# A change to a kernel

A Trainium2 kernel in raw Bass. Each change is traced through the code before it is run; then its result is given, and at the end why.

## The inputs

From the reference program:

~~~python
D_MODEL = 1024
BATCH = 1
SEQ = 512
DEPTH = 1
GLA_HEADS = 4
GLA_QK = D_MODEL // 2
GLA_V = D_MODEL
GLA_DK = GLA_QK // GLA_HEADS
GLA_DV = GLA_V // GLA_HEADS
GLA_LOWRANK = 16
GLA_LOGIT_NORM = 16.0
HGRN_EXPAND = 128
HGRN_HEADS = D_MODEL // HGRN_EXPAND
HGRN_K = D_MODEL
HGRN_V = D_MODEL
HGRN_DV = HGRN_V // HGRN_HEADS
D_FF = ((8 * D_MODEL // 3 + 255) // 256) * 256
CONV_W = 3
CHUNK = 64
EPS = 1e-6
IN_SIZES = (GLA_QK, GLA_QK, GLA_V, GLA_V, GLA_LOWRANK,
            HGRN_K, HGRN_K, HGRN_V, HGRN_V, D_MODEL, D_MODEL)
D_IN = sum(IN_SIZES)
kernel_name = "hybrid_gla_hgrn2_convffn_adaln"
_drawn_inputs = setup_inputs
def setup_inputs(seed: int = 0) -> dict:
    key = jax.random.key(seed)
    ks = jax.random.split(key, 20)
    def nrm(k, shape, scale):
        return jax.random.normal(k, shape, jnp.float32) * scale
    return {
        "x": nrm(ks[0], (BATCH, SEQ, D_MODEL), 1.0),
        "c": nrm(ks[1], (BATCH, D_MODEL), 1.0),
        "w_ada": nrm(ks[2], (DEPTH, D_MODEL, 6 * D_MODEL), 0.5 * D_MODEL ** -0.5),
        "b_ada": nrm(ks[3], (DEPTH, 6 * D_MODEL), 0.02),
        "norm_mix_w": 1.0 + nrm(ks[4], (DEPTH, D_MODEL), 0.02),
        "w_in": nrm(ks[5], (DEPTH, D_MODEL, D_IN), D_MODEL ** -0.5),
        "w_gk2": nrm(ks[6], (DEPTH, GLA_LOWRANK, GLA_QK), GLA_LOWRANK ** -0.5),
        "b_gk2": nrm(ks[7], (DEPTH, GLA_QK), 0.1),
        "gla_norm_w": 1.0 + nrm(ks[8], (DEPTH, GLA_DV), 0.02),
        "hgrn_lb": nrm(ks[9], (DEPTH + 1, HGRN_K), 0.1),
        "hgrn_norm_w": 1.0 + nrm(ks[10], (DEPTH, HGRN_DV), 0.02),
        "w_out": nrm(ks[11], (DEPTH, D_MODEL, D_MODEL), D_MODEL ** -0.5),
        "norm_ffn_w": 1.0 + nrm(ks[12], (DEPTH, D_MODEL), 0.02),
        "w_up": nrm(ks[13], (DEPTH, D_MODEL, 2 * D_FF), D_MODEL ** -0.5),
        "conv_w": nrm(ks[14], (DEPTH, CONV_W, 2 * D_FF), CONV_W ** -0.5),
        "conv_b": nrm(ks[15], (DEPTH, 2 * D_FF), 0.02),
        "w_down": nrm(ks[16], (DEPTH, D_FF, D_MODEL), D_FF ** -0.5),
        "final_norm_w": 1.0 + nrm(ks[17], (D_MODEL,), 0.02),
    }
def setup_inputs(seed=0):
    import zlib
    import numpy as np
    out = dict(_drawn_inputs(seed))
    spreads = {}
    factors = {'b_ada': 2.736,
     'norm_mix_w': 8.0,
     'w_gk2': 2.728,
     'b_gk2': 8.0,
     'gla_norm_w': 27.145,
     'hgrn_lb': 8.0,
     'hgrn_norm_w': 22.985,
     'norm_ffn_w': 22.748,
     'conv_b': 21.99,
     'final_norm_w': 8.503}
    for name, (base, spread) in spreads.items():
        noise = np.random.default_rng([zlib.crc32(name.encode()), seed]).standard_normal(out[name].shape)
        drawn = base * np.exp(spread * noise) if base else spread * noise
        out[name] = __import__('jax').numpy.asarray(drawn.astype(out[name].dtype))
    for name, factor in factors.items():
        out[name] = (out[name] * factor).astype(out[name].dtype)
    return out
~~~

## The kernel

This version passes the check below. Parts that the changes do not touch are left out, as marked.

~~~python
from contextlib import ExitStack
import concourse.bass as bass
from concourse import mybir
F32 = mybir.dt.float32
F32R = mybir.dt.float32r
BF16 = mybir.dt.bfloat16
U32 = mybir.dt.uint32
ALU = mybir.AluOpType
ACT = mybir.ActivationFunctionType
P = 128
D = 1024
T = 512
KT = D // P
TT = T // P
CHUNK = 64
NCH = T // CHUNK
GROUPS = 4
D_FF = 2816
FT = D_FF // P
GLA_QK, GLA_V, LOWRANK = 512, 1024, 16
GLA_DV = GLA_V // GROUPS
HGRN_DV = 128
LOGIT_NORM = 16.0
SCALE2 = 1.0 / 128
EPS = 1e-6
GQ, GK, GV, GG = 0, GLA_QK, 2 * GLA_QK, 2 * GLA_QK + GLA_V
GLR = GG + GLA_V
HQ = GLR + LOWRANK
HF, HI, HG, MA, MB = (HQ + i * D for i in range(1, 6))
UNITS = [(GV, 256), (GV + P, 256), (HI, 256), (HI + P, 256), (GQ, P), (GK, P),
# ... lines 31 to 33 left out
NU = len(UNITS)
U_MIX = 1
U_OUT = U_MIX + GROUPS * NU
U_UP = U_OUT + KT
U_DOWN = U_UP + 2 * FT
U_END = U_DOWN + FT
RING, RAW = 6, 3
AHEAD = 4
BY_DVE = (8, 9, 10, 12, 14, 16)
B_PROJ, B_MISC, B_STATE, B_O = 0, 2, 4, 6
V_BANKS = (1, 0, 4, 5)
OUT_BANKS = (0, 1, 4, 5)
MISC_Z = 2
MISC_T = (2, 3, 2)
MISC_S = (3, 2, 3)
MISC_SS = (3, 2, 3)
V_BADA, V_NMIX, V_NFFN, V_CONVB, V_LB, V_BGK = 0, 48, 56, 64, 108, 124
V_TAP0, V_TAP1, V_C, V_GNW, V_HNW, V_TAP2 = 128, 172, 216, 224, 226, 256
def slot(u):
    return (u + 5) % RING
def raw_slot(u):
    return (u + 2) % RAW
def raw_count(u):
    return u // RAW + 1
def taken_counts(n):
    if n in BY_DVE:
        return True, BY_DVE.index(n) + 1
    return False, len([m for m in range(n + 1) if m not in BY_DVE])
N_DVE = len(BY_DVE)
N_ACT = NU - N_DVE
def build(nc, x, c, w_ada, b_ada, norm_mix_w, w_in, w_gk2, b_gk2, gla_norm_w, hgrn_lb, hgrn_norm_w,
          w_out, norm_ffn_w, w_up, conv_w, conv_b, w_down, final_norm_w, out):
    ctx = ExitStack()
    with ctx:
        def sem(name):
            return ctx.enter_context(nc.semaphore(name))
        def sbuf(stack):
            def alloc(name, shape, dt=F32):
                return stack.enter_context(nc.sbuf_tensor(name, shape, dt))
            return alloc
        sb = sbuf(ctx)
# ... lines 75 to 77 left out
        h_hi = sb("h_hi", [P, KT, T], F32R)
        h_lo = sb("h_lo", [P, KT, T], F32R)
        vecs = sb("vecs", [P, 3 * P])
        ada = sb("ada", [P, 48])
# ... lines 82 to 86 left out
        a_mix = cols[:, 10:18]
# ... lines 88 to 90 left out
        ssq, rst = cols[:, 45:49], cols[:, 49:53]
        qscale = cols[:, 53:54]
        frs = cols[:, 54:58]
        fss = sb("fss", [P, 2 * TT])
        lbt = sb("lbt", [P, 5, KT])
        init = ExitStack()
        si = sbuf(init)
        rows = si("rows", [P, 3, P])
        x_tok = si("x_tok", [P, TT, D])
        x_sq = si("x_sq", [P, TT, D])
        xT = si("xT", [P, KT, T])
        ada_w0 = si("ada_w0", [P, KT, D])
        ada_acc0 = si("ada_acc0", [P, 2, D])
        h_tmp = si("h_tmp", [P, 2, T])
        rb = si("rb", [P, T])
        init.close()
        mix = ExitStack()
        sm = sbuf(mix)
# ... lines 109 to 128 left out
        sq = sm("sq", [P, 2, T])
        oe = sm("oe", [P, 2, T])
        rn = sm("rn", [P, T])
        lrT = sm("lrT", [LOWRANK, T])
        gk2 = sm("gk2", [32 + LOWRANK, T])
        scan_mask = sm("scan_mask", [P, T], BF16)
        causal = sm("causal", [P, P])
        mix.close()
        sf = sbuf(ctx)
        prod = sf("prod", [P, FT, T])
# ... lines 139 to 145 left out
        xT_dram = nc.dram_tensor("xT_saved_dram", [P, KT, T], F32, kind="Internal").ap()
        ps = ctx.enter_context(nc.psum_tensor("ps", [P, 8, T], F32))
# ... lines 148 to 155 left out
        xT_out = sem("xT_out")
# ... lines 157 to 160 left out
        mask_made = sem("mask_made")
# ... lines 162 to 166 left out
        xT_made_act = sem("xT_made_act")
        xT_made_dve = sem("xT_made_dve")
        rdiag_made = sem("rdiag_made")
        rb_done = sem("rb_done")
        rb_made = sem("rb_made")
        ada0_used = sem("ada0_used")
        ada0_summed = sem("ada0_summed")
        ada0_made = sem("ada0_made")
        ada_summed = sem("ada_summed")
        h_tmp_made = sem("h_tmp_made")
        h_hi_made = sem("h_hi_made")
        h_lo_made = sem("h_lo_made")
        hi_made = sem("hi_made")
        lo_made = sem("lo_made")
        proj_done = sem("proj_done")
        taken_act = sem("taken_act")
# ... lines 183 to 185 left out
        gk2_made = sem("gk2_made")
        z_done = sem("z_done")
# ... lines 188 to 208 left out
        ss_taken = sem("ss_taken")
# ... lines 210 to 243 left out
        def unit_view(w):
            return w[0].rearrange("(k p) c -> p k c", p=P)
        win_v, wout_v, wup_v, wada_v = map(unit_view, (w_in, w_out, w_up, w_ada))
        wdown_v = w_down[0].rearrange("(f p) n -> f p n", p=P)
        def prod_wait(eng, g, n):
            m = n - 2
            gg = g
            if m < 0:
                m, gg = m + NU, g - 1
            dve, k = taken_counts(m)
            if dve:
                eng.wait_ge(taken_dve, gg * N_DVE + k)
            else:
                eng.wait_ge(taken_act, gg * N_ACT + k + 1)
        block = ctx.enter_context(nc.Block())
        @block.sync
        def _(sp):
            sp.wait_ge(rows_zero, 1)
            def row(dst, src, n):
                sp.dma_start(rows[dst % P:dst % P + n, dst // P, :], src).then_inc(rows_in, 16)
# ... lines 264 to 274 left out
            def ada0_load(q, k):
                if q:
                    sp.wait_ge(ada0_used, k + 1)
                sp.dma_start(ada_w0[:, k].rearrange("p (a d) -> p a d", a=2),
                             wada_v[:, k, 0:2 * D].rearrange("p (a d) -> p a d", a=2)[:, :, q * T:(q + 1) * T]
                             ).then_inc(ada0_in[k], 16)
            def first_load(u):
                if u >= RAW:
                    sp.wait_ge(lo_made, u - RAW + 1)
                c0 = UNITS[u - U_MIX][0] if u else GLR
                sp.dma_start(raw[:, raw_slot(u)], win_v[:, :, c0:c0 + P]).then_inc(raw_in[raw_slot(u)], 16)
            for k in range(KT):
                ada0_load(0, k)
                if k in (3, 5, 7):
                    first_load((k - 3) // 2)
            first_load(3)
            first_load(4)
            for k in range(KT):
                ada0_load(1, k)
            sp.wait_ge(xT_made_act, KT // 2)
            sp.wait_ge(xT_made_dve, KT // 2)
            sp.dma_start(xT_dram, xT[:]).then_inc(xT_out, 16)
            def load(u, src, free):
                sp.wait_ge(lo_made, free)
                sp.dma_start(raw[:, raw_slot(u)], src).then_inc(raw_in[raw_slot(u)], 16)
            def group_loads(g, first):
                for n in range(NU):
                    c0, step = UNITS[n]
# ... lines 303 to 339 left out
            for t in range(TT):
                for half in range(2):
                    sp.wait_ge(fin_made, 2 * t + half + 1)
                    d = slice(half * T, (half + 1) * T)
                    sp.dma_start(out[0, t * P:(t + 1) * P, d], hres_tok[:, t, d]).then_inc(out_done, 16)
            sp.wait_ge(out_done, 16 * 2 * TT)
        @block.gpsimd
        def _(pool):
            pool.memset(ones[:], 1.0).then_inc(const_made, 1)
            pool.memset(ident[:], 0.0).then_inc(const_made, 1)
            pool.wait_ge(const_made, 2)
            pool.affine_select(out=ident[:], in_=ident[:], compare_op=ALU.not_equal, fill=1.0, base=0,
                               pattern=[[-1, P]], channel_multiplier=1).then_inc(const_made, 1)
            pool.wait_ge(xT_out, 16)
            pool.wait_ge(proj_done, 1)
            pool.dma_start(gk2[32:32 + LOWRANK, :], w_gk2[0]).then_inc(gk2_in, 16)
            pool.memset(scan_mask[:], 1.0).then_inc(mask_made, 1)
            pool.memset(causal[:], 1.0).then_inc(mask_made, 1)
            pool.wait_ge(mask_made, 2)
            pool.memset(scan_mask[:].rearrange("p (c t) -> p c t", t=CHUNK)[:, :, 0:1], 0.0).then_inc(mask_made, 1)
            pool.affine_select(out=causal[:], in_=causal[:], compare_op=ALU.is_ge, fill=0.0, base=0,
                               pattern=[[1, P]], channel_multiplier=-1).then_inc(mask_made, 1)
            pool.wait_ge(mask_made, 4)
            pool.memset(causal[0:CHUNK, CHUNK:P], 0.0).then_inc(mask_made, 1)
            pool.memset(sT[:], 0.0).then_inc(mask_made, 1)
            def times_q(g, h, q):
                s = h % 2
                pool.wait_ge(exp_made, g * 15 + 5 * h + 4)
                pool.tensor_tensor(qs[:, s], qs[:, s], q, ALU.mult).then_inc(qq_made, 1)
                pool.wait_ge(exp_made, g * 15 + 5 * h + 5)
                pool.tensor_tensor(qe[:, s], qe[:, s], q, ALU.mult).then_inc(qq_made, 1)
            def gate_mul(g, w):
                pool.wait_ge(taken_dve, g * N_DVE + taken_counts(10 + 2 * w)[1])
                pool.wait_ge(taken_act, g * N_ACT + taken_counts(11 + 2 * w)[1] + 1)
                pool.tensor_tensor(gate[:, w], gate[:, w], gmul[:], ALU.mult).then_inc(gated, 1)
            def gated_y(g, w):
                pool.wait_ge(gated, g * 4 + w + 1)
                pool.wait_ge(normed, g * 4 + w + 1)
                pool.tensor_tensor(gate[:, w], gate[:, w], oe[:, w % 2], ALU.mult).then_inc(y_made, 1)
            def merge(g, w):
                pool.wait_ge(y_made, g * 4 + w + 1)
                pool.tensor_tensor(merged[:, bass.ds(g * 2 + (w - 2), 1), :].rearrange("p a t -> p (a t)"),
                                   gate[:, w - 2], gate[:, w], ALU.add).then_inc(merged_made, 1)
# ... lines 383 to 411 left out
        def _(act):
            def split_hi(u, count, free):
                act.wait_ge(raw_in[raw_slot(u)], count)
                if free is not None:
                    act.wait_ge(proj_done, free)
                act.activation(w_hi[:, slot(u)].rearrange("p k c -> p (k c)"),
                               raw[:, raw_slot(u)].rearrange("p k c -> p (k c)"), ACT.Copy).then_inc(hi_made, 1)
            def split_hi_g(g, n):
                u = U_MIX + n
                free = u - 5
                if 6 <= n < 10:
                    free = U_MIX + 4
                split_hi(u, (g * (NU // RAW) + raw_count(u)) * 16, g * NU + free)
            act.dma_start(x_tok[:], x[0].rearrange("(t p) d -> p t d", p=P)).then_inc(x_in, 16)
            act.wait_ge(cols_made, 3)
            act.activation(cols[:, 62:63], one_c, ACT.Sigmoid).then_inc(start_act, 1)
            act.wait_ge(vecs_made, 3)
            act.activation(c_act, vecs[:, V_C:V_C + 8], ACT.Sigmoid).then_inc(start_act, 1)
            act.wait_ge(x_in, 16)
            for t in range(TT):
                act.activation(x_sq[:, t], x_tok[:, t], ACT.Square, accum_out=ssq[:, t:t + 1]).then_inc(start_act, 1)
            for k in range(0, KT, 2):
                act.wait_ge(x_turned, k + 1)
                act.activation(xT[:, k], ps[:, 2 + k % 4], ACT.Copy).then_inc(xT_made_act, 1)
            act.wait_ge(start_dve, 8)
            act.activation(rst[:, :], rst[:, :], ACT.Sqrt).then_inc(start_act, 1)
            for u in range(U_MIX + AHEAD):
                split_hi(u, 16 * raw_count(u), None)
            for k in range(KT):
                act.wait_ge(ada0_made, 2 + 2 * (k // 4))
                act.wait_ge(h_tmp_made, k + 1)
                act.activation(h_hi[:, k], h_tmp[:, k % 2], ACT.Identity, bias=ada[:, k:k + 1]).then_inc(h_hi_made, 1)
            act.wait_ge(start_dve, 3)
            act.activation(lbt[:, 1:3].rearrange("p a k -> p (a k)"), lbt[:, 1:3].rearrange("p a k -> p (a k)"),
                           ACT.Exp).then_inc(start_act, 1)
            act.wait_ge(proj_done, 1)
            act.wait_ge(xT_out, 16)
            act.activation(lrT[:, :], ps[0:LOWRANK, B_MISC], ACT.Copy).then_inc(taken_act, 1)
            def exps(g, h, inv):
                s = h % 2
                act.wait_ge(d_made, g * 6 + 2 * h + 2)
                if h == 2:
                    act.wait_ge(o_done, g * 4 + 2)
                act.activation(kp[:, s], d_last[:, s], ACT.Exp, scale=-inv).then_inc(exp_made, 1)
                act.activation(decay[:, h], bcum[:, s, CHUNK - 1::CHUNK], ACT.Exp, scale=inv).then_inc(exp_made, 1)
                act.activation(ks[:, s], d_ref[:, s], ACT.Exp, scale=-inv).then_inc(exp_made, 1)
                act.activation(qs[:, s], d_ref[:, s], ACT.Exp, scale=inv).then_inc(exp_made, 1)
                act.activation(qe[:, s], bcum[:, s], ACT.Exp, scale=inv).then_inc(exp_made, 1)
            def take_kT(g, h, u_free):
                act.wait_ge(turned, g * 3 + h + 1)
                act.wait_ge(u_done, g * 4 + u_free)
                act.activation(kT[:].rearrange("p t c -> p (t c)"), ps[:, MISC_T[h]], ACT.Copy).then_inc(kT_made, 1)
            def take_o(g, w, nw):
                act.wait_ge(o_done, g * 4 + w + 1)
                act.wait_ge(y_made, g * 4 + max(w - 1, 0))
                act.wait_ge(ss_done, g * 3 + w // 2)
                act.activation(sq[:, w % 2], ps[:, B_O + w % 2], ACT.Square).then_inc(sq_made, 1)
                act.activation(oe[:, w % 2], ps[:, B_O + w % 2], ACT.Copy, scale=nw).then_inc(o_taken, 1)
            def root(g, i, bank, dv):
                act.wait_ge(ss_done, g * 3 + i + 1)
                act.wait_ge(normed, g * 4 + (0, 2, 3)[i])
                act.activation(rn[:], ps[:, bank], ACT.Ln, bias=eps_c, scale=SCALE2 / dv).then_inc(ss_taken, 1)
                act.wait_ge(ss_taken, g * 3 + i + 1)
                act.activation(rn[:], rn[:], ACT.Exp, scale=-0.5).then_inc(rn_made, 1)
            def group(g, first):
                for n in range(NU):
                    if n in (0, 1) or n >= 5:
                        split_hi_g(g, n + AHEAD)
                    if n == 4:
                        for m in (6, 7, 8):
# ... lines 482 to 484 left out
                    if n == 11:
                        exps(g, 2, 1.0)
                    act.wait_ge(proj_done, g * NU + n + 2)
                    bank = ps[:, V_BANKS[n] if first and n < 4 else B_PROJ + (U_MIX + n) % 2]
                    if n < 4:
                        act.activation(v[:, n], bank, ACT.Copy).then_inc(taken_act, 1)
                    if n == 4:
                        act.wait_ge(qq_made, g * 6)
                        act.activation(qry[:, 1], bank, ACT.Copy).then_inc(taken_act, 1)
                    if n == 5:
                        act.activation(key[:, 1], bank, ACT.Copy).then_inc(taken_act, 1)
# ... lines 496 to 551 left out
            def split_u(u):
                split_hi(u, 16 * raw_count(u), u - 5)
# ... lines 554 to 579 left out
            def conv_unit(r, m):
                u = U_UP + m
                if not (isinstance(r, int) and m < 2):
                    split_hi(u + AHEAD, (r * 2 + raw_count(u + AHEAD)) * 16, r * 6 + u + AHEAD - 5)
                ch = r * 3 + (m // 2) + (m % 2) * FT
                act.wait_ge(proj_done, r * 6 + u + 1)
                act.activation(conv[:, m], ps[:, m], ACT.Identity, bias=vecs[:, bass.ds(ch + V_CONVB, 1)],
                               scale=vecs[:, bass.ds(ch + V_TAP2, 1)]).then_inc(conv_a, 1)
            def silu_unit(r, m):
                act.wait_ge(conv_made, r * 6 + m + 1)
                act.activation(conv[:, m], conv[:, m], ACT.Silu).then_inc(gate_made, 1)
# ... lines 591 to 610 left out
            def prod_hi(r, f, free):
                act.wait_ge(prod_made, r * 6 + f + 1)
                act.wait_ge(proj_done, free)
                act.activation(h_hi[:, f % 6], prod[:, bass.ds(r * 6 + f, 1), :].rearrange("p a t -> p (a t)"),
                               ACT.Copy).then_inc(p_hi_made, 1)
# ... lines 616 to 631 left out
        def _(dve):
            def split_lo(u, count):
                dve.wait_ge(hi_made, count)
                dve.tensor_tensor(w_lo[:, slot(u)].rearrange("p k c -> p (k c)"),
                                  raw[:, raw_slot(u)].rearrange("p k c -> p (k c)"),
                                  w_hi[:, slot(u)].rearrange("p k c -> p (k c)").bitcast(F32),
                                  ALU.subtract).then_inc(lo_made, 1)
# ... lines 639 to 657 left out
            def ada0_rows(q, k):
                dve.wait_ge(ada0_in[k], 16 * (q + 1))
                if k == 0:
                    ins = dve.tensor_scalar(ada_acc0[:, q], ada_w0[:, 0], c_act[:, 0:1], None, ALU.mult)
                else:
                    dve.wait_ge(ada0_used, q * KT + k)
                    ins = dve.scalar_tensor_tensor(out=ada_acc0[:, q], in0=ada_w0[:, k], scalar=c_act[:, k:k + 1],
                                                   in1=ada_acc0[:, q], op0=ALU.mult, op1=ALU.add)
                ins.then_inc(ada0_used, 1)
            def ada0_finish(q):
                def half(ap):
                    return ap.rearrange("p (a b) -> p a b", b=8)[:, :, 4 * q:4 * q + 4]
                dve.wait_ge(ada0_summed, q + 1)
                dve.tensor_tensor(half(ada[:, 0:16]), ps[:, 7, 8 * q:8 * q + 8].rearrange("p (a b) -> p a b", b=4),
                                  half(vecs[:, V_BADA:V_BADA + 16]), ALU.add).then_inc(ada0_made, 1)
                dve.wait_ge(ada0_made, 2 * q + 1)
                dve.scalar_tensor_tensor(out=a_mix[:, 4 * q:4 * q + 4], in0=ada[:, 8 + 4 * q:12 + 4 * q], scalar=1.0,
                                         in1=vecs[:, V_NMIX + 4 * q:V_NMIX + 4 * q + 4],
                                         op0=ALU.add, op1=ALU.mult).then_inc(ada0_made, 1)
                dve.wait_ge(ada0_made, 2 * q + 2)
            def h_scaled(k):
                if k >= 2:
                    dve.wait_ge(h_lo_made, k - 1)
                dve.scalar_tensor_tensor(out=h_tmp[:, k % 2], in0=xT[:, k], scalar=a_mix[:, k:k + 1], in1=rb[:],
                                         op0=ALU.mult, op1=ALU.mult).then_inc(h_tmp_made, 1)
            def h_rest(k):
                dve.wait_ge(h_tmp_made, k + 1)
                dve.wait_ge(h_hi_made, k + 1)
                dve.scalar_tensor_tensor(out=h_lo[:, k], in0=h_tmp[:, k % 2], scalar=ada[:, k:k + 1],
                                         in1=h_hi[:, k].bitcast(F32), op0=ALU.add, op1=ALU.subtract
                                         ).then_inc(h_lo_made, 1)
            for k in range(KT):
                ada0_rows(0, k)
                if k < 4:
                    j = 2 * k + 1
                    dve.wait_ge(x_turned, j + 1)
                    dve.tensor_copy(xT[:, j], ps[:, 2 + j % 4]).then_inc(xT_made_dve, 1)
                if k == 3:
                    dve.wait_ge(start_act, 6)
                    dve.tensor_scalar(rst, ssq, 1.0 / D, EPS, ALU.mult, ALU.add).then_inc(start_dve, 1)
                    dve.wait_ge(start_dve, 7)
                    dve.reciprocal(rst, rst).then_inc(start_dve, 1)
                if k == 5:
                    split_lo(0, 1)
                if k == 6:
                    dve.wait_ge(start_act, 7)
                    for t in range(TT):
                        dve.tensor_scalar(h_tmp[:, 1, t * P:(t + 1) * P], ident[:], rst[:, t:t + 1], None,
                                          ALU.mult).then_inc(rdiag_made, 1)
            split_lo(1, 2)
            split_lo(2, 3)
            dve.wait_ge(rb_done, 1)
            dve.tensor_copy(rb[:], ps[:, 6]).then_inc(rb_made, 1)
            split_lo(3, 4)
            split_lo(4, 5)
            dve.wait_ge(rb_made, 1)
            dve.wait_ge(xT_made_act, KT // 2)
            dve.wait_ge(xT_made_dve, KT // 2)
            ada0_finish(0)
            rows_after = (0, 2, 2, 4)
            done = 0
            h_scaled(0)
            for k in range(4):
                if k < 3:
                    h_scaled(k + 1)
                h_rest(k)
                for _ in range(rows_after[k]):
                    ada0_rows(1, done)
                    done += 1
            ada0_finish(1)
            h_scaled(4)
            for k in range(4, KT):
                if k < KT - 1:
                    h_scaled(k + 1)
                h_rest(k)
            dve.wait_ge(start_act, 8)
            dve.tensor_tensor(lbt[:, 3], lbt[:, 1], lbt[:, 2], ALU.add).then_inc(start_dve, 1)
            dve.wait_ge(start_dve, 9)
            dve.reciprocal(lbt[:, 4], lbt[:, 3]).then_inc(start_dve, 1)
            dve.wait_ge(start_dve, 10)
            dve.tensor_tensor(lb, lbt[:, 1], lbt[:, 4], ALU.mult).then_inc(start_dve, 1)
            dve.wait_ge(start_dve, 11)
            dve.tensor_scalar(omlb, lb, -1.0, 1.0, ALU.mult, ALU.add).then_inc(start_dve, 1)
            dve.wait_ge(xT_out, 16)
            dve.wait_ge(mask_made, 6)
            dve.wait_ge(gk2_in, 16)
            def decays(g, h, b):
                b3 = bcum[:, b].rearrange("p (c t) -> p c t", t=CHUNK)
                if h:
                    dve.wait_ge(ln_made, g * 2 + h)
                dve.wait_ge(exp_made, g * 15 + (0, 0, 5)[h])
                src = lg[:, max(h - 1, 0)]
                dve.tensor_tensor_scan(bcum[:, b], scan_mask[:], src, 0.0, ALU.mult, ALU.add).then_inc(scan_made, 1)
                dve.wait_ge(scan_made, g * 3 + h + 1)
                for dst, at in ((d_last, CHUNK - 1), (d_ref, CHUNK // 2 - 1)):
                    dve.tensor_tensor(dst[:, b].rearrange("p (c t) -> p c t", t=CHUNK), b3,
                                      b3[:, :, at:at + 1].to_broadcast([P, NCH, CHUNK]),
                                      ALU.subtract).then_inc(d_made, 1)
            def times_k(g, h):
                s = h % 2
                for i, e in enumerate((kp, ks)):
                    dve.wait_ge(exp_made, g * 15 + 5 * h + (1, 3)[i])
                    if h == 0:
                        ins = dve.tensor_tensor(e[:, s], e[:, s], key[:, 1], ALU.mult)
                    else:
                        ins = dve.scalar_tensor_tensor(out=e[:, s], in0=key[:, h - 1],
                                                       scalar=omlb[:, bass.ds(g * 2 + (h - 1), 1)], in1=e[:, s],
                                                       op0=ALU.mult, op1=ALU.mult)
                    ins.then_inc(kk_made, 1)
            def mask_scores(g, h):
                dve.wait_ge(scored, g * 3 + h + 1)
                dve.wait_ge(o_done, g * 4 + (0, 2, 3)[h])
                dve.memset(cols[:, 63:64], 0.0)
                dve.copy_predicated(sT[:], causal[:].bitcast(U32).unsqueeze(1).to_broadcast([P, TT, P]),
                                    ps[:, MISC_S[h]].rearrange("p (t i) -> p t i", i=P)).then_inc(sT_made, 1)
# ... lines 773 to 786 left out
            def silu(g, n, buf):
                dve.wait_ge(sig_made, g * 8 + (3, 4, 5, 6, 7, 8)[BY_DVE.index(n)])
                dve.tensor_tensor(buf, ps[:, B_PROJ + (U_MIX + n) % 2], buf, ALU.mult).then_inc(taken_dve, 1)
            def ada_rows(g, m):
                dve.wait_ge(ada_in[m % 2], (g * 4 + m // 2 + 1) * 16)
                if m == 0:
                    dve.wait_ge(ada_summed, g)
                    ins = dve.tensor_scalar(ada_acc[:], ada_w[:, 0], c_act[:, 0:1], None, ALU.mult)
                else:
                    dve.wait_ge(ada_used, g * KT + m)
                    ins = dve.scalar_tensor_tensor(out=ada_acc[:], in0=ada_w[:, m % 2], scalar=c_act[:, m:m + 1],
                                                   in1=ada_acc[:], op0=ALU.mult, op1=ALU.add)
                ins.then_inc(ada_used, 1)
            def norm(g, w, i):
                dve.wait_ge(rn_made, g * 3 + i + 1)
                dve.wait_ge(o_taken, g * 4 + w + 1)
                dve.tensor_tensor(oe[:, w % 2], oe[:, w % 2], rn[:], ALU.mult).then_inc(normed, 1)
            with dve.Fori(0, GROUPS) as g:
                dve.wait_ge(z_done, g)
                dve.tensor_copy(gk2[0:LOWRANK, 0:P], gk2[32:32 + LOWRANK, bass.ds(g * P, P)]).then_inc(gk2_made, 1)
                for n in range(NU):
                    ms = [n + AHEAD] if (n in (0, 1) or n >= 5) else ([6, 7, 8] if n == 4 else [])
                    for m in ms:
                        split_lo(U_MIX + m, g * NU + U_MIX + m + 1)
                    if 1 <= n < 9:
                        ada_rows(g, n - 1)
                    if n == 3:
                        dve.wait_ge(z_done, g + 1)
                        dve.tensor_scalar(lg[:, 0], ps[:, MISC_Z], vecs[:, bass.ds(g + V_BGK, 1)], None, ALU.add
                                          ).then_inc(z_made, 1)
                        dve.wait_ge(soft_step, g * 3 + 3)
                        dve.scalar_tensor_tensor(out=lg[:, 0], in0=lg[:, 0], scalar=0.0, in1=lg[:, 1],
                                                 op0=ALU.min, op1=ALU.subtract).then_inc(la_made, 1)
                        dve.wait_ge(la_made, g + 1)
                        decays(g, 0, 0)
# ... lines 822 to 853 left out
                    if n == 17:
                        dve.wait_ge(ada_summed, g + 1)
                        dve.tensor_tensor(ada[:, bass.ds(g * 8 + 16, 8)], ps[:, B_STATE + 1, 3 * P:3 * P + 8],
                                          vecs[:, bass.ds(g * 8 + V_BADA + 16, 8)], ALU.add).then_inc(ada_made, 1)
                        norm(g, 3, 2)
            for k in range(KT):
                if k == 6:
                    split_lo(U_OUT + 4, U_OUT + 5)
                    split_lo(U_OUT + 5, U_OUT + 6)
                dve.wait_ge(m_hi_made, k + 1)
                dve.tensor_tensor(h_lo[:, k], merged[:, k], h_hi[:, k].bitcast(F32), ALU.subtract).then_inc(m_lo_made, 1)
            dve.wait_ge(ada_made, GROUPS)
            dve.scalar_tensor_tensor(out=a_ffn, in0=ada[:, 32:40], scalar=1.0, in1=vecs[:, V_NFFN:V_NFFN + 8],
                                     op0=ALU.add, op1=ALU.mult).then_inc(a_ffn_made, 1)
            dve.wait_ge(const_made, 3)
            dve.wait_ge(m_lo_made, KT)
# ... lines 870 to 887 left out
            def take_token_major(t):
                dve.wait_ge(ht_done, t + 1)
                dve.tensor_copy(hres_tok[:, t].rearrange("p (a b) -> p a b", a=2),
                                ps[:, B_O - 2 * (t % 2):B_O - 2 * (t % 2) + 2]).then_inc(ht_made, 1)
# ... lines 892 to 908 left out
            def taps(r, m, b, end):
                ch = r * 3 + (m // 2) + (m % 2) * FT if end is None else end + (m % 2) * FT
                dve.wait_ge(conv_a, r * 6 + b + 1)
                dve.scalar_tensor_tensor(out=conv[:, m, 1:T], in0=ps[:, m, 0:T - 1],
                                         scalar=vecs[:, bass.ds(ch + V_TAP1, 1)], in1=conv[:, m, 1:T],
                                         op0=ALU.mult, op1=ALU.add).then_inc(conv_b_, 1)
                dve.wait_ge(conv_b_, r * 6 + b + 1)
                dve.scalar_tensor_tensor(out=conv[:, m, 2:T], in0=ps[:, m, 0:T - 2],
                                         scalar=vecs[:, bass.ds(ch + V_TAP0, 1)], in1=conv[:, m, 2:T],
                                         op0=ALU.mult, op1=ALU.add).then_inc(conv_made, 1)
            def up_round(r, first):
                for m in range(6):
                    u = U_UP + m + AHEAD
                    if not (first and m < 2):
                        split_lo(u, r * 6 + u + 1)
                    taps(r, m, m, None)
# ... lines 925 to 931 left out
            def prod_lo(r, f):
                dve.wait_ge(p_hi_made, r * 6 + f + 1)
                dve.tensor_tensor(h_lo[:, f % 6], prod[:, bass.ds(r * 6 + f, 1), :].rearrange("p a t -> p (a t)"),
                                  h_hi[:, f % 6].bitcast(F32), ALU.subtract).then_inc(p_lo_made, 1)
# ... lines 936 to 965 left out
        def _(pe):
            def three(dst, pairs, start=True, stop=True):
                n = len(pairs)
                for i, ((a_hi, a_lo), (b_hi, b_lo)) in enumerate(pairs):
                    pe.matmul(dst, a_hi, b_hi, start=start and i == 0, stop=False)
                    pe.matmul(dst, a_hi, b_lo, start=False, stop=False)
                    last = pe.matmul(dst, a_lo, b_hi, start=False, stop=stop and i == n - 1)
                return last
            def unit(u, bank):
                s = slot(u)
                return three(ps[:, bank], [((w_hi[:, s, k], w_lo[:, s, k]), (h_hi[:, k], h_lo[:, k]))
                                           for k in range(KT)])
# ... lines 978 to 992 left out
            last.then_inc(rb_done, 1)
            def ada0_sums(q):
                pe.wait_ge(ada0_used, KT * (q + 1))
                for m in range(8):
                    last = pe.matmul(ps[:, 7, 8 * q + m:8 * q + m + 1], ada_acc0[:, q, m * P:(m + 1) * P],
                                     ones[:, 0:1], start=True, stop=True)
                last.then_inc(ada0_summed, 1)
            ada0_sums(0)
            pe.wait_ge(vecs_made, 3)
            pe.wait_ge(lo_made, U_MIX + AHEAD)
            pe.wait_ge(xT_made_act, KT // 2)
            pe.wait_ge(xT_made_dve, KT // 2)
            for k in range(KT):
                if k == 4:
                    ada0_sums(1)
                pe.wait_ge(h_lo_made, k + 1)
                last = three(ps[:, B_MISC], [((w_hi[:, slot(0), k], w_lo[:, slot(0), k]), (h_hi[:, k], h_lo[:, k]))],
                             start=k == 0, stop=k == KT - 1)
                if k == KT - 1:
                    last.then_inc(proj_done, 1)
                for t in range(TT):
                    tok = slice(t * P, (t + 1) * P)
                    last = three(ps[:, V_BANKS[t]].rearrange("p (a b) -> p a b", b=P),
                                 [((h_hi[:, k, tok], h_lo[:, k, tok]), (w_hi[:, 0:4, k], w_lo[:, 0:4, k]))],
                                 start=k == 0, stop=k == KT - 1)
                    if k == KT - 1:
                        last.then_inc(proj_done, 1)
            def turn(g, h):
                pe.wait_ge(kk_made, g * 6 + 2 * h + 1)
                for t in range(TT):
                    last = pe.transpose(ps[:, MISC_T[h], t * P:(t + 1) * P], kp[:, h % 2, t * P:(t + 1) * P], ident[:])
                last.then_inc(turned, 1)
            def score(g, h):
                pe.wait_ge(kk_made, g * 6 + 2 * h + 2)
                pe.wait_ge(qq_made, g * 6 + 2 * h + 1)
                half = CHUNK // 2
                for t in range(TT):
                    for j in range(0, P, half):
                        i = slice(t * P + j, t * P + (j // CHUNK + 1) * CHUNK)
                        last = pe.matmul(ps[j:j + half, MISC_S[h], i], ks[:, h % 2, t * P + j:t * P + j + half],
                                         qs[:, h % 2, i], start=True, stop=True)
                last.then_inc(scored, 1)
            def chunk_states(g, w, h):
                pe.wait_ge(kT_made, g * 3 + h + 1)
                pe.wait_ge(state_made, g * 28 + 7 * w)
                for i in range(NCH - 1):
                    if w == 0 and i == 1:
                        pe.wait_ge(ada_made, g)
                    rows_ = slice(CHUNK * (i % 2), CHUNK * (i % 2) + CHUNK)
                    last = pe.matmul(ps[:, B_STATE + i % 2, (i // 2) * P:(i // 2 + 1) * P], kT[rows_, i // 2],
                                     v[rows_, i // 2, w * P:(w + 1) * P], start=True, stop=True)
                last.then_inc(u_done, 1)
# ... lines 1045 to 1057 left out
            def square_sums(g, i, w):
                if i == 0:
                    pe.wait_ge(sq_summed, g + 1)
                else:
                    pe.wait_ge(sq_made, g * 4 + w + 1)
                pe.matmul(ps[:, MISC_SS[i]], ones[:], sq[:, w % 2], start=True, stop=True).then_inc(ss_done, 1)
            def group(g, first):
                for n in range(NU):
                    u = U_MIX + n
                    if n == 0 and not first:
                        pe.wait_ge(lo_made, g * NU + U_MIX + 4)
                    elif n >= 4:
                        pe.wait_ge(lo_made, g * NU + u + 1)
                    if first and n in (4, 5):
                        pe.wait_ge(taken_act, n - 2)
                    elif not (first and n < 4):
                        prod_wait(pe, g, n)
# ... lines 1075 to 1081 left out
                    else:
                        last = unit(u, bank)
                    last.then_inc(proj_done, 1)
                    if n == (4 if first else 2):
                        pe.wait_ge(gk2_made, g + 1)
                        pe.wait_ge(taken_act, g * N_ACT + 1)
                        pe.wait_ge(ss_taken, g * 3)
                        pe.matmul(ps[:, MISC_Z], gk2[0:LOWRANK, 0:P], lrT[:], start=True, stop=True).then_inc(z_done, 1)
                    if n == 6:
                        score(g, 0)
                    if n == 7:
# ... lines 1093 to 1134 left out
            def interleaved(u0, banks, ready, step):
                pe.wait_ge(lo_made, u0 + 4)
                for k in range(KT):
                    pe.wait_ge(ready, step * (k + 1))
                    for i, bank in enumerate(banks):
                        s = slot(u0 + i)
                        last = three(ps[:, bank], [((w_hi[:, s, k], w_lo[:, s, k]), (h_hi[:, k], h_lo[:, k]))],
                                     start=k == 0, stop=k == KT - 1)
                        if k == KT - 1:
                            last.then_inc(proj_done, 1)
# ... lines 1145 to 1158 left out
            def token_major(t):
                if t == 0:
                    pe.wait_ge(gf_made, 1)
                if t == 1:
                    pe.wait_ge(hres_made, KT)
                if t >= 2:
                    pe.wait_ge(ht_made, t - 1)
                for k in range(KT):
                    last = pe.transpose(ps[:, B_O - 2 * (t % 2) + k // 4, (k % 4) * P:(k % 4 + 1) * P],
                                        hres[:, k, t * P:(t + 1) * P], ident[:])
                last.then_inc(ht_done, 1)
# ... lines 1170 to 1174 left out
            def up_unit(r, m, b):
                pe.wait_ge(lo_made, r * 6 + U_UP + b + 1)
                return unit(U_UP + m, m)
# ... lines 1178 to 1189 left out
            def down(f_slot, u, t, half, start=False, stop=False):
                s = slot(u)
                tok = slice(t * P, (t + 1) * P)
                cols_ = slice(4 * half, 4 * half + 4)
                return three(ps[:, 2 * t + half].rearrange("p (a b) -> p a b", b=P),
                             [((h_hi[:, f_slot, tok], h_lo[:, f_slot, tok]),
                               (w_hi[:, s, cols_], w_lo[:, s, cols_]))], start=start, stop=stop)
            def down_unit(f, start):
                for t in range(TT):
                    for half in range(2):
                        last = down(f % 6, U_DOWN + f, t, half, start=start)
                last.then_inc(proj_done, 1)
# ... lines 1202 to 1218 left out
_INS = ["x", "c", "w_ada", "b_ada", "norm_mix_w", "w_in", "w_gk2", "b_gk2", "gla_norm_w", "hgrn_lb",
        "hgrn_norm_w", "w_out", "norm_ffn_w", "w_up", "conv_w", "conv_b", "w_down", "final_norm_w"]
def kernel(**inputs):
# ... lines 1222 to 1226 left out
    for name in _INS:
        a = np.ascontiguousarray(inputs[name])
        arrays[f"in_{name}_dram"] = a
        args.append(nc.dram_tensor(f"in_{name}_dram", a.shape, mybir.dt.from_np(a.dtype), kind="ExternalInput").ap())
    out = nc.dram_tensor("out_dram", (1, T, D), F32, kind="ExternalOutput").ap()
# ... lines 1232 to 1235 left out
~~~

## The check

Each version is built for the chip and then run in the instruction-level simulator with its race detector on. The run must end, and the outputs must be finite and agree with the reference within bounds. A version can fail by a data race, a semaphore race, a deadlock, NaN or inf, wrong values, a read of memory that it has not written, or a refusal by the build. The simulator fills memory that was never written with NaN and refuses most reads of bytes that still belong to an earlier tile.

## Change 1, to the kernel above

~~~diff
--- before.py
+++ after.py
@@ -93,11 +93,15 @@
         frs = cols[:, 54:58]
         fss = sb("fss", [P, 2 * TT])
         lbt = sb("lbt", [P, 5, KT])
+        lrT = sb("lrT", [LOWRANK, T])
+        gk2 = sb("gk2", [32 + LOWRANK, T])
+        scan_mask = sb("scan_mask", [P, T], BF16)
+        causal = sb("causal", [P, P])
         init = ExitStack()
         si = sbuf(init)
         rows = si("rows", [P, 3, P])
         x_tok = si("x_tok", [P, TT, D])
-        x_sq = si("x_sq", [P, TT, D])
+        xn = si("xn", [P, KT, T])
         xT = si("xT", [P, KT, T])
         ada_w0 = si("ada_w0", [P, KT, D])
         ada_acc0 = si("ada_acc0", [P, 2, D])
@@ -129,10 +133,6 @@
         sq = sm("sq", [P, 2, T])
         oe = sm("oe", [P, 2, T])
         rn = sm("rn", [P, T])
-        lrT = sm("lrT", [LOWRANK, T])
-        gk2 = sm("gk2", [32 + LOWRANK, T])
-        scan_mask = sm("scan_mask", [P, T], BF16)
-        causal = sm("causal", [P, P])
         mix.close()
         sf = sbuf(ctx)
         prod = sf("prod", [P, FT, T])
@@ -169,6 +169,7 @@
         rdiag_made = sem("rdiag_made")
         rb_done = sem("rb_done")
         rb_made = sem("rb_made")
+        xn_made = sem("xn_made")
         ada0_used = sem("ada0_used")
         ada0_summed = sem("ada0_summed")
         ada0_made = sem("ada0_made")
@@ -283,12 +284,11 @@
                     sp.wait_ge(lo_made, u - RAW + 1)
                 c0 = UNITS[u - U_MIX][0] if u else GLR
                 sp.dma_start(raw[:, raw_slot(u)], win_v[:, :, c0:c0 + P]).then_inc(raw_in[raw_slot(u)], 16)
+            first_load(0)
             for k in range(KT):
                 ada0_load(0, k)
-                if k in (3, 5, 7):
-                    first_load((k - 3) // 2)
-            first_load(3)
-            first_load(4)
+                if k % 2:
+                    first_load(k // 2 + 1)
             for k in range(KT):
                 ada0_load(1, k)
             sp.wait_ge(xT_made_act, KT // 2)
@@ -350,8 +350,6 @@
             pool.wait_ge(const_made, 2)
             pool.affine_select(out=ident[:], in_=ident[:], compare_op=ALU.not_equal, fill=1.0, base=0,
                                pattern=[[-1, P]], channel_multiplier=1).then_inc(const_made, 1)
-            pool.wait_ge(xT_out, 16)
-            pool.wait_ge(proj_done, 1)
             pool.dma_start(gk2[32:32 + LOWRANK, :], w_gk2[0]).then_inc(gk2_in, 16)
             pool.memset(scan_mask[:], 1.0).then_inc(mask_made, 1)
             pool.memset(causal[:], 1.0).then_inc(mask_made, 1)
@@ -361,6 +359,13 @@
                                pattern=[[1, P]], channel_multiplier=-1).then_inc(mask_made, 1)
             pool.wait_ge(mask_made, 4)
             pool.memset(causal[0:CHUNK, CHUNK:P], 0.0).then_inc(mask_made, 1)
+            pool.wait_ge(rb_made, 1)
+            pool.wait_ge(start_act, 6)
+            for k in range(KT):
+                pool.wait_ge(xT_made_dve if k % 2 else xT_made_act, k // 2 + 1)
+                pool.tensor_tensor(xn[:, k], xT[:, k], rb[:], ALU.mult).then_inc(xn_made, 1)
+            pool.wait_ge(xT_out, 16)
+            pool.wait_ge(proj_done, 1)
             pool.memset(sT[:], 0.0).then_inc(mask_made, 1)
             def times_q(g, h, q):
                 s = h % 2
@@ -429,23 +434,29 @@
             act.activation(c_act, vecs[:, V_C:V_C + 8], ACT.Sigmoid).then_inc(start_act, 1)
             act.wait_ge(x_in, 16)
             for t in range(TT):
-                act.activation(x_sq[:, t], x_tok[:, t], ACT.Square, accum_out=ssq[:, t:t + 1]).then_inc(start_act, 1)
+                act.activation(xn[:, 2 * t:2 * t + 2].rearrange("p a b -> p (a b)"), x_tok[:, t], ACT.Square, accum_out=ssq[:, t:t + 1]).then_inc(start_act, 1)
             for k in range(0, KT, 2):
                 act.wait_ge(x_turned, k + 1)
                 act.activation(xT[:, k], ps[:, 2 + k % 4], ACT.Copy).then_inc(xT_made_act, 1)
+            split_hi(0, 16, None)
             act.wait_ge(start_dve, 8)
             act.activation(rst[:, :], rst[:, :], ACT.Sqrt).then_inc(start_act, 1)
-            for u in range(U_MIX + AHEAD):
+            for u in range(1, U_MIX + AHEAD):
                 split_hi(u, 16 * raw_count(u), None)
             for k in range(KT):
                 act.wait_ge(ada0_made, 2 + 2 * (k // 4))
-                act.wait_ge(h_tmp_made, k + 1)
-                act.activation(h_hi[:, k], h_tmp[:, k % 2], ACT.Identity, bias=ada[:, k:k + 1]).then_inc(h_hi_made, 1)
+                act.wait_ge(xn_made, k + 1)
+                act.activation(h_hi[:, k], xn[:, k], ACT.Identity, bias=ada[:, k:k + 1],
+                               scale=a_mix[:, k:k + 1]).then_inc(h_hi_made, 1)
+                if k >= 2:
+                    act.wait_ge(h_lo_made, k - 1)
+                act.activation(h_tmp[:, k % 2], xn[:, k], ACT.Identity, bias=ada[:, k:k + 1],
+                               scale=a_mix[:, k:k + 1]).then_inc(h_tmp_made, 1)
+            split_hi(U_MIX + AHEAD, 16 * raw_count(U_MIX + AHEAD), None)
             act.wait_ge(start_dve, 3)
             act.activation(lbt[:, 1:3].rearrange("p a k -> p (a k)"), lbt[:, 1:3].rearrange("p a k -> p (a k)"),
                            ACT.Exp).then_inc(start_act, 1)
             act.wait_ge(proj_done, 1)
-            act.wait_ge(xT_out, 16)
             act.activation(lrT[:, :], ps[0:LOWRANK, B_MISC], ACT.Copy).then_inc(taken_act, 1)
             def exps(g, h, inv):
                 s = h % 2
@@ -473,9 +484,10 @@
                 act.activation(rn[:], ps[:, bank], ACT.Ln, bias=eps_c, scale=SCALE2 / dv).then_inc(ss_taken, 1)
                 act.wait_ge(ss_taken, g * 3 + i + 1)
                 act.activation(rn[:], rn[:], ACT.Exp, scale=-0.5).then_inc(rn_made, 1)
+            act.wait_ge(xT_out, 16)
             def group(g, first):
                 for n in range(NU):
-                    if n in (0, 1) or n >= 5:
+                    if n == 0 and not first or n == 1 or n >= 5:
                         split_hi_g(g, n + AHEAD)
                     if n == 4:
                         for m in (6, 7, 8):
@@ -675,17 +687,10 @@
                                          in1=vecs[:, V_NMIX + 4 * q:V_NMIX + 4 * q + 4],
                                          op0=ALU.add, op1=ALU.mult).then_inc(ada0_made, 1)
                 dve.wait_ge(ada0_made, 2 * q + 2)
-            def h_scaled(k):
-                if k >= 2:
-                    dve.wait_ge(h_lo_made, k - 1)
-                dve.scalar_tensor_tensor(out=h_tmp[:, k % 2], in0=xT[:, k], scalar=a_mix[:, k:k + 1], in1=rb[:],
-                                         op0=ALU.mult, op1=ALU.mult).then_inc(h_tmp_made, 1)
             def h_rest(k):
                 dve.wait_ge(h_tmp_made, k + 1)
-                dve.wait_ge(h_hi_made, k + 1)
-                dve.scalar_tensor_tensor(out=h_lo[:, k], in0=h_tmp[:, k % 2], scalar=ada[:, k:k + 1],
-                                         in1=h_hi[:, k].bitcast(F32), op0=ALU.add, op1=ALU.subtract
-                                         ).then_inc(h_lo_made, 1)
+                dve.tensor_tensor(h_lo[:, k], h_tmp[:, k % 2], h_hi[:, k].bitcast(F32), ALU.subtract
+                                  ).then_inc(h_lo_made, 1)
             for k in range(KT):
                 ada0_rows(0, k)
                 if k < 4:
@@ -697,39 +702,29 @@
                     dve.tensor_scalar(rst, ssq, 1.0 / D, EPS, ALU.mult, ALU.add).then_inc(start_dve, 1)
                     dve.wait_ge(start_dve, 7)
                     dve.reciprocal(rst, rst).then_inc(start_dve, 1)
-                if k == 5:
-                    split_lo(0, 1)
+                if k in (3, 4, 5):
+                    split_lo(k - 3, k - 2)
                 if k == 6:
                     dve.wait_ge(start_act, 7)
                     for t in range(TT):
                         dve.tensor_scalar(h_tmp[:, 1, t * P:(t + 1) * P], ident[:], rst[:, t:t + 1], None,
                                           ALU.mult).then_inc(rdiag_made, 1)
-            split_lo(1, 2)
-            split_lo(2, 3)
             dve.wait_ge(rb_done, 1)
             dve.tensor_copy(rb[:], ps[:, 6]).then_inc(rb_made, 1)
             split_lo(3, 4)
+            ada0_finish(0)
             split_lo(4, 5)
-            dve.wait_ge(rb_made, 1)
-            dve.wait_ge(xT_made_act, KT // 2)
-            dve.wait_ge(xT_made_dve, KT // 2)
-            ada0_finish(0)
-            rows_after = (0, 2, 2, 4)
+            rows_after = (1, 2, 2, 3)
             done = 0
-            h_scaled(0)
             for k in range(4):
-                if k < 3:
-                    h_scaled(k + 1)
                 h_rest(k)
                 for _ in range(rows_after[k]):
                     ada0_rows(1, done)
                     done += 1
             ada0_finish(1)
-            h_scaled(4)
             for k in range(4, KT):
-                if k < KT - 1:
-                    h_scaled(k + 1)
                 h_rest(k)
+            split_lo(U_MIX + AHEAD, U_MIX + AHEAD + 1)
             dve.wait_ge(start_act, 8)
             dve.tensor_tensor(lbt[:, 3], lbt[:, 1], lbt[:, 2], ALU.add).then_inc(start_dve, 1)
             dve.wait_ge(start_dve, 9)
@@ -738,8 +733,6 @@
             dve.tensor_tensor(lb, lbt[:, 1], lbt[:, 4], ALU.mult).then_inc(start_dve, 1)
             dve.wait_ge(start_dve, 11)
             dve.tensor_scalar(omlb, lb, -1.0, 1.0, ALU.mult, ALU.add).then_inc(start_dve, 1)
-            dve.wait_ge(xT_out, 16)
-            dve.wait_ge(mask_made, 6)
             dve.wait_ge(gk2_in, 16)
             def decays(g, h, b):
                 b3 = bcum[:, b].rearrange("p (c t) -> p c t", t=CHUNK)
@@ -801,11 +794,15 @@
                 dve.wait_ge(rn_made, g * 3 + i + 1)
                 dve.wait_ge(o_taken, g * 4 + w + 1)
                 dve.tensor_tensor(oe[:, w % 2], oe[:, w % 2], rn[:], ALU.mult).then_inc(normed, 1)
-            with dve.Fori(0, GROUPS) as g:
-                dve.wait_ge(z_done, g)
+            def group(g, first):
+                if not first:
+                    dve.wait_ge(z_done, g)
                 dve.tensor_copy(gk2[0:LOWRANK, 0:P], gk2[32:32 + LOWRANK, bass.ds(g * P, P)]).then_inc(gk2_made, 1)
+                if first:
+                    dve.wait_ge(xT_out, 16)
+                    dve.wait_ge(mask_made, 6)
                 for n in range(NU):
-                    ms = [n + AHEAD] if (n in (0, 1) or n >= 5) else ([6, 7, 8] if n == 4 else [])
+                    ms = [n + AHEAD] if (n == 0 and not first or n == 1 or n >= 5) else ([6, 7, 8] if n == 4 else [])
                     for m in ms:
                         split_lo(U_MIX + m, g * NU + U_MIX + m + 1)
                     if 1 <= n < 9:
@@ -856,6 +853,9 @@
                         dve.tensor_tensor(ada[:, bass.ds(g * 8 + 16, 8)], ps[:, B_STATE + 1, 3 * P:3 * P + 8],
                                           vecs[:, bass.ds(g * 8 + V_BADA + 16, 8)], ALU.add).then_inc(ada_made, 1)
                         norm(g, 3, 2)
+            group(0, True)
+            with dve.Fori(1, GROUPS) as g:
+                group(g, False)
             for k in range(KT):
                 if k == 6:
                     split_lo(U_OUT + 4, U_OUT + 5)
@@ -1003,14 +1003,14 @@
             pe.wait_ge(xT_made_act, KT // 2)
             pe.wait_ge(xT_made_dve, KT // 2)
             for k in range(KT):
-                if k == 4:
-                    ada0_sums(1)
                 pe.wait_ge(h_lo_made, k + 1)
                 last = three(ps[:, B_MISC], [((w_hi[:, slot(0), k], w_lo[:, slot(0), k]), (h_hi[:, k], h_lo[:, k]))],
                              start=k == 0, stop=k == KT - 1)
                 if k == KT - 1:
                     last.then_inc(proj_done, 1)
                 for t in range(TT):
+                    if k == 3 and t == 3:
+                        ada0_sums(1)
                     tok = slice(t * P, (t + 1) * P)
                     last = three(ps[:, V_BANKS[t]].rearrange("p (a b) -> p a b", b=P),
                                  [((h_hi[:, k, tok], h_lo[:, k, tok]), (w_hi[:, 0:4, k], w_lo[:, 0:4, k]))],
@@ -1061,6 +1061,12 @@
                 else:
                     pe.wait_ge(sq_made, g * 4 + w + 1)
                 pe.matmul(ps[:, MISC_SS[i]], ones[:], sq[:, w % 2], start=True, stop=True).then_inc(ss_done, 1)
+            def low_rank(g):
+                pe.wait_ge(gk2_made, g + 1)
+                pe.wait_ge(taken_act, g * N_ACT + 1)
+                if not isinstance(g, int):
+                    pe.wait_ge(ss_taken, g * 3)
+                pe.matmul(ps[:, MISC_Z], gk2[0:LOWRANK, 0:P], lrT[:], start=True, stop=True).then_inc(z_done, 1)
             def group(g, first):
                 for n in range(NU):
                     u = U_MIX + n
@@ -1068,6 +1074,8 @@
                         pe.wait_ge(lo_made, g * NU + U_MIX + 4)
                     elif n >= 4:
                         pe.wait_ge(lo_made, g * NU + u + 1)
+                    if first and n == 4:
+                        low_rank(0)
                     if first and n in (4, 5):
                         pe.wait_ge(taken_act, n - 2)
                     elif not (first and n < 4):
@@ -1082,11 +1090,8 @@
                     else:
                         last = unit(u, bank)
                     last.then_inc(proj_done, 1)
-                    if n == (4 if first else 2):
-                        pe.wait_ge(gk2_made, g + 1)
-                        pe.wait_ge(taken_act, g * N_ACT + 1)
-                        pe.wait_ge(ss_taken, g * 3)
-                        pe.matmul(ps[:, MISC_Z], gk2[0:LOWRANK, 0:P], lrT[:], start=True, stop=True).then_inc(z_done, 1)
+                    if n == 2:
+                        low_rank(g)
                     if n == 6:
                         score(g, 0)
                     if n == 7:
~~~

### Trace

1. The diff, in order.
- SBUF: `lrT`, `gk2`, `scan_mask`, `causal` leave the `mix` stack for the persistent one, placed before `init`. `x_sq` becomes `xn` [P,8,512], also 16 KiB per partition.
- New semaphore `xn_made`.
- SP: `first_load(0)` goes first, then loads 1 to 4 after odd k.
- Pool: `gk2` DMA and masks run early; eight multiplies write `xn`; the `xT_out` and `proj_done` waits now guard only `sT`.
- ACT: squares go into `xn`, `split_hi(0)` is earlier, and ACT makes both `h_hi` and `h_tmp` from `xn`. `split_hi(5)` leaves group 0, and the `xT_out` wait follows `lrT`.
- DVE: `h_scaled` is gone, `h_rest` is a plain subtract, splits and `ada0_rows` are reordered, and group 0 is unrolled.
- PE: `ada0_sums(1)` sits at k=3, t=3. `low_rank` runs before unit 4 in group 0, and at n==2 otherwise.

2. Allocation. The four moved tensors take 2 + 2 + 1 + 0.5 = 5.5 KiB per partition. They were last in `mix`, so the mix peak is unchanged, while the init and final phases grow 5.5 KiB. The full total cannot be formed from the printed lines. `init` and `mix` both start 5.5 KiB later, so their relative overlap is unchanged. Only the live time of the old `x_sq` bytes changes.

3. Loads. `raw_slot` for u=0..4 is 2,0,1,2,0. The queue is L0, a0, a1, L1, a2, a3, L2, a4, a5, L3 (waits `lo_made` 1), a6, a7, L4 (waits 2). Does L3 block what DVE needs for `lo_made` 1? DVE reaches `split_lo(0, 1)` at k=3, needing a0..a3, `x_turned` 8, `start_act` 6 and `hi_made` 1. ACT's `split_hi(0,16,None)` needs L0 only. `lo_made` 2 comes at k=4 with a4 and `hi_made` 2; ACT reaches that after Sqrt, whose `start_dve` 8 comes from DVE at k=3. `lo_made` 3 at k=5 needs a5 and L2, both before L3. No cycle.

4. Unit 5. ACT waits `raw_in[1]` >= 32. Its load is in partly left-out `group_loads`. Even if that load sat behind `proj_done`, ACT waits here only after its h loop and DVE calls `split_lo(5, 6)` only after all `h_rest`, so PE can deliver those counts. `slot(5)`=4 is outside slots 0:4 and `slot(0)`=5. Counts are `hi_made` 6 and `lo_made` 6. Both engines drop the n=0 split in group 0 only, so the counts match.

5. `xn` writers. Squares raise `start_act` to 3..6, after two sigmoids. Pool waits `start_act` 6 before overwriting, so the WAW is ordered. For k=0 it waits `xT_made_act` 1, k=1 `xT_made_dve` 1, k=7 `xT_made_dve` 4; ACT makes even tiles and DVE odd ones. `rb_made` 1 covers `rb`. All operands are in SBUF, legal for GpSimd. The square's output view is [P,1024], equal to `x_tok[:, t]`.

6. `h_tmp`. `h_tmp[:, 1]` first holds the diagonals PE reads for `rb`. ACT's k=1 write follows `xn_made` 2, which follows `rb_made`, which follows `rb_done`. For k=2 ACT waits `h_lo_made` 1, for k=7 `h_lo_made` 6, so DVE has finished the tile two back.

7. `h_rest` drops `h_hi_made`. Is `h_hi[:, k]` complete at `h_tmp_made` k+1? Both come from ACT, `h_hi` first. The Trainium skill (PSUM page) makes ScalarE's queue strict FIFO and fires engine-attached updates on completion. The kernel's counted waits, such as `exp_made` +1 for `kp`, likewise need in-order completion. PE gets both halves through `h_lo_made`. The arithmetic is (x·rb)·a + ada, evaluated identically for `h_hi` and `h_tmp`, so the residual is sound. A pointer scale is already used in `take_o` and `conv_unit`.

8. The `ada` loop. ACT k=4 waits `ada0_made` 4. DVE gives it in `ada0_finish(1)` after `h_rest` 0..3 and 1+2+2+3 = 8 rows. PE at k=3, t=3 needs `ada0_used` 16; DVE issues the last three rows after `h_rest(3)` without needing PE. Bank 7 is not among the open banks 2,1,0,4,5, so its start flag clears none of their bits. `ada0_finish(0)` reads bank 7 before the rows that raise `ada0_used` to 16, so PE cannot write during that read. The second half writes ada columns 4..7 and 12..15, disjoint from ACT's k<4 reads.

9. `if n == 2: low_rank(g)` has no `not first`. Does group 0 issue it twice? It follows an unconditional `last.then_inc(proj_done, 1)`. The prologue already gives 1+4 = 5, and ACT at n=4 waits for 6. If units 0..3 reached the increment in group 0, these waits would be met four early. The loop must leave before it for `first and n < 4`; that line is left out, but the counts demand it. So group 0 has one call, at n=4.

10. `low_rank(0)` writes bank 2 after `taken_act` 1, ACT's `lrT` copy, and `gk2_made` 1. DVE's `gk2` copy needs `gk2_in` 16 only, from an early Pool DMA. `z_done` is 1 per group. Unit 4 then waits `taken_act` 2 for bank 1, unit 5 waits 3 for bank 0. No cycle.

11. Reuse of `init` bytes. ACT writes `lrT`, persistent now, before `xT_out`; `v` follows `xT_out` and `proj_done` 2. Pool's `sT` waits `xT_out` and `proj_done` 1. DVE writes only `gk2` before `xT_out` and `mask_made` 6; the sixth is `sT`, hence after `proj_done` 1. `proj_done` 1 implies `h_lo_made` 8, so every `xn`, `rb`, `h_tmp` and `ada_acc0` read is over. SP's first `ada_w` load has its wait in left-out lines; whether it overlies `xn` is not decidable there.

12. DVE unrolling. `Fori(1, GROUPS)` after `group(0, True)` keeps every g-based count. `z_done` g guards the `gk2` overwrite from g=1; g=0 has no earlier reader. Integer g inside `bass.ds` gives plain offsets. The hidden body lines are unaltered.

13. Weighing. No certain fault appears. The riskiest new access is DVE's read of `h_hi[:, k]` without `h_hi_made`, closed by `dve.wait_ge(h_tmp_made, k + 1)` on a later instruction of the same FIFO engine. Residual risks are the unseen space total and the unseen SP guard on `ada_w` against the longer-lived `xn`. The forecast is a pass.

Verdict before the run: it passes the check (chance of passing: 80 in 100).

### Result

The version passed the check.

## Why change 1 passed

A near version deadlocked:

~~~text
DeadlockException: Deadlock detected!
simulate(): machine quiescent with 47 timeline(s) still parked — deadlock:
  core 0 I-1804: parked on SemWait { wait: SyncWait { sync_type: semaphore, id: 142, ant_name: Some("hi_made"), wait_mode: sem_ge_imm, wait_value: Some(1), wait_reg: None }, receive_overhead_ns: 7 }
  core 0 I-3029: parked on SemWait { wait: SyncWait { sync_type: semaphore, id: 131, ant_name: Some("rdiag_made"), wait_mode: sem_ge_imm, wait_value: Some(4), wait_reg: None }, receive_overhead_ns: 29 }
[cut]
~~~

From that version to this one:

~~~diff
--- before.py
+++ after.py
@@ -439,7 +439,8 @@
                 act.wait_ge(x_turned, k + 1)
                 act.activation(xT[:, k], ps[:, 2 + k % 4], ACT.Copy).then_inc(xT_made_act, 1)
+            split_hi(0, 16, None)
             act.wait_ge(start_dve, 8)
             act.activation(rst[:, :], rst[:, :], ACT.Sqrt).then_inc(start_act, 1)
-            for u in range(U_MIX + AHEAD):
+            for u in range(1, U_MIX + AHEAD):
                 split_hi(u, 16 * raw_count(u), None)
             for k in range(KT):
@@ -702,6 +703,6 @@
                     dve.wait_ge(start_dve, 7)
                     dve.reciprocal(rst, rst).then_inc(start_dve, 1)
-                if k in (1, 3, 5):
-                    split_lo(k // 2, k // 2 + 1)
+                if k in (3, 4, 5):
+                    split_lo(k - 3, k - 2)
                 if k == 6:
                     dve.wait_ge(start_act, 7)
~~~

The easiest place to break was the start-up handshake between ACT and DVE. ACT waits `act.wait_ge(start_dve, 8)` before the Sqrt, and DVE raises `start_dve` to 8 only with `dve.reciprocal(rst, rst)` at k == 3.

In the near version DVE called `split_lo(0, 1)` at k == 1, waiting for `hi_made` 1. Every `split_hi` stood behind ACT's `start_dve` 8 wait. DVE never reached k == 3 and ACT never reached unit 0. The message shows the `hi_made` wait for value 1 parked. The wait for `rdiag_made` 4 is likely PE's, downstream of it, since DVE makes the diagonals at k == 6. ACT's parked wait is not in the printed part.

This version changes both sides. `split_hi(0, 16, None)` stands ahead of the `start_dve` wait, and `if k in (3, 4, 5)` puts `split_lo(0, 1)` after the reciprocal in DVE's program order. From the code, the later DVE position alone opens this cycle; each edit by itself is not run. The deciding rule comes from the code: a wait must not precede, on its own engine, the increment that its producer needs first.

On a chip. No chip run of this version is shown, and a pass in the simulator leaves that open.

The trace in hindsight. The forecast was right. Step 3 decided it: it put `lo_made` 1 at k=3 and tied ACT's Sqrt to `start_dve` 8 from k=3, closing the cycle that caught the near version.

Step 3 is loose in "needs L0 only": ACT also passes `act.wait_ge(x_turned, k + 1)` up to 7 first; the step's `x_turned` 8 covers it.

Step 9 inferred a left-out branch from the counts. Steps 2, 4 and 11 left the space total, `group_loads` and the `ada_w` guard open; the pass settles these for the checker. Step 13 ranked the `h_hi` read riskiest, not the handshake.

To carry over. When work is moved earlier in one engine's start-up stream, list what its producer engine waits for before making the operand, and check that none of those increments comes later in the moved engine's own order.
